# A change to a kernel

A Trainium2 kernel in Tile. Each change is traced through the code before it is run; then its result is given, and at the end why.

## The inputs

From the reference program:

~~~python
D_MODEL = 1024
BATCH = 1
SEQ = 1024
DEPTH = 1
RWKV_HEADS = 8
RWKV_HD = 64
RWKV_W = RWKV_HEADS * RWKV_HD
DECAY_LORA = 64
ICLR_LORA = 64
VRES_LORA = 32
GATE_LORA = 128
LNX_EPS = 64e-5
SB_HEADS = 8
SB_HD = 64
SB_W = SB_HEADS * SB_HD
SB_BLOCK = 128
MEM_LEN = 256
MEM_HEADS = 4
MEM_HD = 128
MEM_W = MEM_HEADS * MEM_HD
N_BRANCH = 3
BRANCH_W = 512
D_FF = 2816
CONV_W = 3
NORM_EPS = 1e-6
RWKV_SPLITS = (RWKV_W, RWKV_W, RWKV_W, DECAY_LORA, ICLR_LORA, GATE_LORA)
RWKV_COLS = sum(RWKV_SPLITS)
IN_COLS = RWKV_COLS + 3 * SB_W + MEM_W + N_BRANCH * D_MODEL
kernel_name = "hybrid_rwkv7_stickbreak_memxattn_convffn"
~~~

The reference program's inputs, by name, type and shape:

~~~text
x: float32 [1, 1024, 1024]
mem: float32 [1, 256, 1024]
norm1_g: float32 [1, 1024]
w_in: float32 [1, 1024, 6912]
shift_mu: float32 [1, 1792]
decay_w0: float32 [1, 512]
decay_w2: float32 [1, 64, 512]
iclr_a0: float32 [1, 512]
iclr_a2: float32 [1, 64, 512]
gate_g2: float32 [1, 128, 512]
k_k: float32 [1, 512]
k_a: float32 [1, 512]
r_k: float32 [1, 8, 64]
lnx_g: float32 [1, 512]
lnx_b: float32 [1, 512]
vres_v0: float32 [0, 512]
vres_v1: float32 [0, 512, 32]
vres_v2: float32 [0, 32, 512]
sb_q_norm_g: float32 [1, 64]
sb_k_norm_g: float32 [1, 64]
mem_norm_g: float32 [1, 1024]
w_mem_kv: float32 [1, 1024, 1024]
mem_q_norm_g: float32 [1, 128]
mem_k_norm_g: float32 [1, 128]
w_branch: float32 [1, 3, 512, 1024]
w_out: float32 [1, 1024, 1024]
norm2_g: float32 [1, 1024]
w_up: float32 [1, 1024, 5632]
conv_w: float32 [1, 3, 5632]
conv_b: float32 [1, 5632]
w_down: float32 [1, 2816, 1024]
~~~

## The kernel

This version passes the check below. Parts that the changes do not touch are left out, as marked.

~~~python
import itertools
import math
from contextlib import ExitStack
import numpy as np
import concourse.bass as bass
import concourse.tile as tile
from concourse import mybir
from concourse._compat import with_exitstack
F32 = mybir.dt.float32
F32R = mybir.dt.float32r
BF16 = mybir.dt.bfloat16
AF = mybir.ActivationFunctionType
# ... lines 13 to 41 left out
class Trunk:
    def __init__(self, ctx, tc, I, out):
        self.ctx, self.tc, self.nc, self.I, self.out = ctx, tc, tc.nc, I, out
        self.uid = 0
        self.pin = False
# ... lines 47 to 56 left out
    def par(self, name, i=0, n=1):
        o, _ = PCOLS[name]
        return self.params[:, o + i : o + i + n]
    def load_w(self, src):
        raw = self.pool_wt.tile([128, 1024], F32, name=self.nm("wr"), tag="wr", bufs=2)
# ... lines 62 to 67 left out
    def split_w(self, src):
        raw = self.load_w(src)
        hi = self.pool_wt.tile([128, 1024], F32R, name=self.nm("wh"), tag="wh", bufs=2)
        lo = self.pool_wt.tile([128, 1024], F32R, name=self.nm("wl"), tag="wl", bufs=2)
# ... lines 72 to 86 left out
    def pinned(self, ins):
        if self.pin:
            self.tc.keep_in_program_order(ins)
    def mmul(self, *a, **k):
        self.pinned(self.nc.tensor.matmul(*a, **k))
    def colsum(self, out, sq, ones, start=True, stop=True):
        for q in (0, 64):
            self.mmul(out[q : q + 64], sq[:, q : q + 64], ones, start=start, stop=stop)
    def setup(self):
# ... lines 96 to 101 left out
        self.pool_wt = E(tc.tile_pool(name="weights", bufs=2))
# ... lines 103 to 139 left out
    def startup(self):
        nc = self.nc
        self.xhi, self.xlo, sqs, ws = [], [], [], []
        first = (12, 13, 4)
        for k in range(8):
# ... lines 145 to 148 left out
            hi = self.pool_x.tile([128, 1024], F32R, name=f"xhi{k}")
            lo = self.pool_x.tile([128, 1024], F32R, name=f"xlo{k}")
# ... lines 151 to 154 left out
            if k < 6 and k % 2 == 0:
                if k < 4:
                    hi = self.pool_wt.tile([128, 1024], F32R, name=self.nm("wh"), tag="wh", bufs=2)
                    lo = self.pool_wt.tile([128, 1024], F32R, name=self.nm("wl"), tag="wl", bufs=2)
                else:
                    hi, lo = self.t4(dt=F32R), self.t4(dt=F32R)
                ws.append(self.split_raw(raww, hi, lo))
            sq = self.t4("qk")
# ... lines 163 to 205 left out
    def shifted(self, ti, tag, pp=None):
        nc = self.nc
        pp = pp or self.proj(self.I["w_in"][ti])
# ... lines 209 to 245 left out
    def shift_item(self, ti, out, name):
        w = self.split_w(self.I["w_in"][ti])
        yield
        pp = [self.ps("mm"), self.ps("mm")]
# ... lines 250 to 262 left out
    def rwkv_prep(self, p, krv, need):
# ... lines 264 to 266 left out
        halves = [slice(0, 512), slice(512, 1024)]
# ... lines 268 to 280 left out
        nc.scalar.activation(P, k, AF.Square, scale=self.par("k_k", p))
        kp = self.t4("qk")
        nc.scalar.activation(kp, a, AF.Identity, scale=self.par("k_a", p), bias=self.omka[:, p : p + 1])
# ... lines 284 to 300 left out
        nc.scalar.activation(P, cc, AF.Exp, scale=-EXPM, bias=self.offs[:, 0:1])
        pc = self.pc[p]
        nc.scalar.activation(pc, cc.rearrange("p (c s) -> p c s", c=NC)[:, :, 63], AF.Exp, scale=-EXPM)
        nc.scalar.activation(Q, cc, AF.Exp, scale=EXPM, bias=self.offs[:, 1:2])
# ... lines 305 to 384 left out
        nc.scalar.activation(g, g, AF.Copy, scale=self.par("lnx_g", p))
# ... lines 386 to 425 left out
    def stage2(self):
# ... lines 427 to 433 left out
        A, Y, W, S = (slice(o, o + 64) for o in range(0, 256, 64))
        Ls, VTs = {}, {}
        norm = iter(())
        def load(g, p, what="LV"):
            if "L" in what:
                last = (g * 4 + p) % 8 == 7
                Ls[g, p] = self.t4("it", n=1080)[:, :1024] if last else self.t4("at")
                nc.sync.dma_start(Ls[g, p], self.scr[p, g])
            if "V" in what and p % 2 == 0:
                V2 = self.t4("qk")
                for h2 in range(2):
                    nc.sync.dma_start(V2[hq[h2], h2 * 256 : h2 * 256 + 256], self.vd[p // 2, h2, g].rearrange("s c i -> s (c i)"))
                nc.sync.dma_start(V2[:, 512:768], self.td[p // 2, g].rearrange("h s p i -> (h s) (p i)"))
                for i in range(2):
                    VTs[g, p + i] = [V2[:, h2 * 256 + i * 128 : h2 * 256 + i * 128 + 128] for h2 in range(2)], V2[:, 512 + i * 128 : 640 + i * 128]
# ... lines 449 to 457 left out
        for c in range(NC):
# ... lines 459 to 502 left out
            if c % 4 == 3:
                for _ in norm:
                    pass
                norm = self.norm_quarter(c // 4)
# ... lines 507 to 509 left out
    def norm_quarter(self, i):
# ... lines 511 to 523 left out
        rs = self.small("hf", [128, 16], bufs=4)
        self.rsqrt(rs, vs, 16, 1.0 / 64, 64e-5)
        yield
        for gs in groups:
            for y, j in gs:
                nc.vector.tensor_scalar(y, y, nm[:, j : j + 1], rs[:, j : j + 1], ALU.add, ALU.mult)
            yield
    def group_norm(self):
# ... lines 532 to 536 left out
        for p in range(4):
# ... lines 538 to 545 left out
            nc.vector.tensor_tensor(y, gg, bg, ALU.add)
# ... lines 547 to 555 left out
    def sb_v(self):
# ... lines 557 to 559 left out
        def item(jg, kt):
            hi, lo = self.split_w(self.I["w_v"][kt])
# ... lines 562 to 564 left out
            def mm(kk, j):
# ... lines 566 to 568 left out
                for pi, (a, b) in enumerate(((self.xhi, hi), (self.xlo, hi), (self.xhi, lo))):
                    self.mmul(out[jg][j], a[k][:, js], b[:, w], start=(k == 0 and pi == 0), stop=(k == 7 and pi == 2))
            for i in range(4):
# ... lines 572 to 576 left out
                if kt == 3:
# ... lines 578 to 580 left out
                    nc.scalar.activation(raw[:, (jj % 2) * 512 : (jj % 2 + 1) * 512], out[jg][i], AF.Copy, scale=self.rsc[:, jj : jj + 1])
# ... lines 582 to 589 left out
    def differ(self):
# ... lines 591 to 595 left out
        for i, raw in enumerate(self.raw):
            v = self.t4("A")
            nc.sync.dma_start(v.rearrange("s (e c) -> s e c", e=2), self.vsd[i * 256 : i * 256 + 256].rearrange("(e s) c -> s e c", e=2))
            nc.vector.tensor_tensor(v, v, raw, ALU.subtract)
# ... lines 600 to 624 left out
    def proj_item(self, src, fin, hook={}):
        w = self.split_w(src)
# ... lines 627 to 650 left out
        for it in items:
# ... lines 652 to 658 left out
    def gate_item(self, b, d, hook={}, keep=None):
        nc = self.nc
        def fin(pp):
            g = self.t4()
            for h in range(2):
                nc.scalar.activation(g[:, h * 512 : (h + 1) * 512], pp[h], AF.Copy)
# ... lines 665 to 673 left out
    def sb_qk(self, p, out):
        nc = self.nc
        st = {}
        lo64, hi64 = slice(0, 64), slice(64, 128)
        def k_fin(pp):
            kr, sq = self.t4(), self.t4()
            for h in range(2):
                nc.scalar.activation(kr[:, h * 512 : (h + 1) * 512], pp[h], AF.Copy)
            nc.scalar.activation(sq, kr, AF.Square)
            st["k"] = sq, kr
        def k_ss():
            st["ex"] = self.expand_heads(self.head_norm(self.head_ss(st["k"][0]), 2, SBD, 1.0))
        def k_bc():
            kr = st["k"][1]
            bc = self.bcast_heads(st["ex"])
            for h in range(2):
                hs = slice(h * 512, (h + 1) * 512)
                nc.vector.scalar_tensor_tensor(kr[:, hs], kr[:, hs], self.par("sbk"), bc[h], ALU.mult, ALU.mult)
            st["K"] = [], []
        def k_split(i):
# ... lines 694 to 698 left out
            nc.scalar.activation(K[i][q], kr[q], AF.Copy)
            nc.scalar.activation(K[i][o], kr[q], AF.Copy)
            nc.vector.tensor_tensor(KL[i][q], kr[q], K[i][q].bitcast(F32), ALU.subtract)
            nc.vector.tensor_tensor(KL[i][o], kr[q], K[i][q].bitcast(F32), ALU.subtract)
        def q_fin(pp):
            qr, sq = self.t4(), self.t4()
            for h in range(2):
                nc.scalar.activation(qr[:, h * 512 : (h + 1) * 512], pp[h], AF.Copy)
            nc.scalar.activation(sq, qr, AF.Square)
            st["q"] = sq, qr
        def q_split(i):
            qr = st["q"][1]
            st.setdefault("S", []).append(self.t4("qk", F32R))
            S = st["S"][i]
            q, o = (lo64, hi64) if i == 0 else (hi64, lo64)
            g = self.par("sbq")[q]
            nc.scalar.activation(S[q], qr[q], AF.Copy, scale=g)
            nc.vector.scalar_tensor_tensor(S[o], qr[q], g, S[q].bitcast(F32), ALU.mult, ALU.subtract)
# ... lines 717 to 725 left out
    def sb_attn(self, qk, need):
        nc = self.nc
        units = [(p, half, h2, half * 4 + bb) for p in range(4) for h2 in range(2) for half in range(2) for bb in range(4)]
        st = {}
        def front(u):
# ... lines 731 to 733 left out
            W = (b + 1) * 128
            ts = slice(b * 128, (b + 1) * 128)
            sn = self.t4("at", n=1024)
            for w0 in range(0, W, 512):
                w1 = min(w0 + 512, W)
                pz = self.ps("g")
                self.mmul(pz[:, : w1 - w0], S[h2][:, ts], K[h2][:, w0:w1], start=True, stop=False)
                self.mmul(pz[:, : w1 - w0], S[h2][:, ts], KL[h2][:, w0:w1], start=False, stop=True)
                i = 2 * b + h2
                nc.scalar.activation(sn[:, w0:w1], pz[:, : w1 - w0], AF.Sigmoid, scale=nf[:, i : i + 1])
            st[u] = sn
        def weigh(u):
            W = (units[u][3] + 1) * 128
            sn = st[u]
            self.pinned(nc.vector.tensor_tensor_scan(sn[:, :W][:, ::-1], sn[:, :W][:, ::-1], self.smask[:, 1024 - W :][:, ::-1], 1.0, ALU.mult, ALU.max))
        def mid(u):
            b = units[u][3]
            W = (b + 1) * 128
            at, sn = self.t4("at"), st[u]
            st[u] = at
            for w0 in range(0, W, 512):
# ... lines 755 to 758 left out
                nc.scalar.activation(at[:, w0:w1], pt[:, : w1 - w0], AF.Copy)
        def back(u):
# ... lines 761 to 763 left out
                st["py"] = self.ps("mm")
            py = st["py"]
            ts = slice(b % 4 * 64, b % 4 * 64 + 128)
            for j in range(b + 2):
                vo = (j % 2) * 512 + p * 128 + h2 * 64
                for i, at in enumerate(ats):
                    if j <= b + i:
                        self.mmul(
                            py[i * 64 : i * 64 + 64, ts], self.v[j // 2][:, vo : vo + 64], at[:, j * 128 : (j + 1) * 128],
# ... lines 773 to 784 left out
        for u in range(len(units) + 4):
# ... lines 786 to 791 left out
            elif u < len(units):
# ... lines 793 to 800 left out
    def mem_kv(self):
        nc = self.nc
        mhi, mlo, sqs, st = [], [], [], {}
        def prep():
            i = len(sqs)
            raw, sq = self.t4(), self.t4()
            hi, lo = self.t4("qk", F32R), self.t4("qk", F32R)
            nc.sync.dma_start(raw, self.I["memT"][:, i * 1024 : (i + 1) * 1024])
            nc.scalar.activation(sq, raw, AF.Square)
            for kk in range(4):
                ks = slice(kk * 256, (kk + 1) * 256)
                g = self.par("memg", i * 4 + kk)
                nc.scalar.activation(hi[:, ks], raw[:, ks], AF.Copy, scale=g)
                nc.vector.scalar_tensor_tensor(lo[:, ks], raw[:, ks], g, hi[:, ks].bitcast(F32), ALU.mult, ALU.subtract)
            mhi.append(hi)
            mlo.append(lo)
            sqs.append(sq)
        def ss():
            pst = self.ps("g")
            for j in range(2):
                for k in range(8):
                    o = (k % 4) * 256 + j * 128
                    self.colsum(pst[:, j : j + 1], sqs[k // 4][:, o : o + 128], self.ones[:, 0:1], k == 0, k == 7)
# ... lines 824 to 831 left out
        def mv(kt):
# ... lines 833 to 846 left out
            if kt == 3:
                vm = self.t4()
                for j in range(2):
                    nc.scalar.activation(vm[:, j * 512 : (j + 1) * 512], pv[j], AF.Copy, scale=st["r"][0][:, j : j + 1])
                nc.scalar.dma_start(self.vmd, vm)
            yield
        def mk(h):
# ... lines 854 to 857 left out
            sq, kr = st["k"]
# ... lines 859 to 865 left out
            nc.scalar.activation(sq[:, hs], pk, AF.Square)
            nc.scalar.activation(kr[:, hs], pk, AF.Copy, scale=self.par("memk"))
            self.mk = sq, kr, *st["r"]
            yield
        return prep, ss, [mv(i) for i in range(4)], [mk(h) for h in range(4)]
    def mem_kss(self):
        nc = self.nc
        sq, kr, rm, rm2 = self.mk
        pst = self.ps("g")
        for h in range(4):
            for j in range(2):
                i = h * 2 + j
                self.colsum(pst[:, i : i + 1], sq[:, i * 128 : (i + 1) * 128], self.ones[:, 0:1])
# ... lines 879 to 888 left out
    def mem_kbc(self):
# ... lines 890 to 897 left out
        self.vm = self.t4("A")
        nc.sync.dma_start(self.vm, self.vmd)
        self.kx = [self.t4("A", F32R), self.t4("A", F32R)]
        nc.scalar.activation(self.kx[0], kr, AF.Copy)
        nc.vector.tensor_tensor(self.kx[1], kr, self.kx[0].bitcast(F32), ALU.subtract)
    def mem_q(self, h, out, hook):
        nc = self.nc
        st = []
        def fin(pp):
            sq = self.t4()
            qhi, qlo = self.t4("qk", F32R), self.t4("qk", F32R)
            for i in range(2):
                hs = slice(i * 512, (i + 1) * 512)
                nc.scalar.activation(qhi[:, hs], pp[i], AF.Copy, scale=self.par("memq"))
                nc.scalar.activation(sq[:, hs], pp[i], AF.Square)
                nc.vector.scalar_tensor_tensor(qlo[:, hs], pp[i], self.par("memq"), qhi[:, hs].bitcast(F32), ALU.mult, ALU.subtract)
            st.extend((sq, qhi, qlo))
        def ss():
            sq, qhi, qlo = st
            pst = self.ps("g")
            for j in range(8):
                self.colsum(pst[:, j : j + 1], sq[:, j * 128 : (j + 1) * 128], self.ones[:, 0:1])
            out.extend((qhi, qlo, self.head_norm(pst, 1, 128, 128 ** -0.5)))
        return self.proj_item(self.I["w_in"][26 + h], fin, hook), ss
    def mem_attn(self, mq, need):
# ... lines 923 to 925 left out
        def front(v):
# ... lines 927 to 931 left out
            for b2 in range(2):
# ... lines 933 to 942 left out
                for u in range(2):
                    o = (b2 * 2 + u) * 256
                    nc.scalar.activation(
                        e[:, o : o + 256], pz[:, u * 256 : (u + 1) * 256], AF.Exp, bias=nb[:, u : u + 1],
                        scale=f[:, fs.start + u : fs.start + u + 1], accum_out=sm[:, b2 * 2 + u : b2 * 2 + u + 1])
# ... lines 948 to 952 left out
        def mid(v):
            e, pT = es[v], self.t4("at")
            for j in range(2):
# ... lines 956 to 958 left out
                nc.scalar.activation(pT[:, j * 512 : (j + 1) * 512], pt, AF.Copy)
            es[v] = pT
        def back(v):
# ... lines 962 to 967 left out
            nc.scalar.activation(y, py, AF.Copy)
# ... lines 969 to 978 left out
    def split_y(self, ys, last=False):
# ... lines 980 to 982 left out
        else:
            hi = self.pool_a.tile([128, 4, 1024], F32R, name=self.nm("yhi"), tag="inst")
            his = [hi[:, k] for k in range(4)]
        out = []
        for hi, y in zip(his, ys):
            lo = self.t4("A", F32R)
            nc.scalar.activation(hi, y, AF.Copy)
            nc.vector.tensor_tensor(lo, y, hi.bitcast(F32), ALU.subtract)
            out.append((hi, lo))
# ... lines 992 to 1002 left out
    def branch_item(self, b, d, st, first):
# ... lines 1004 to 1009 left out
        if not first:
# ... lines 1011 to 1013 left out
        pp = [self.ps("mm"), self.ps("mm")]
        for k in range(4):
            self.branch_mm(d, st["w", d // 2], st["y"], pp, k)
# ... lines 1017 to 1021 left out
        for h in range(2):
            hs = slice(h * 512, (h + 1) * 512)
            nc.vector.tensor_tensor(g[:, hs], pp[h], g[:, hs], ALU.mult)
        if not first:
            nc.gpsimd.tensor_tensor(g, g, o, ALU.add)
        nc.gpsimd.dma_start(self.mrd[d], g)
        yield
    def branch(self, b, first):
        st = {}
        def load():
            st["y"] = self.load_y(b)
        items = []
        for d in range(8):
            if (b, d) not in self.stored:
                items.append(self.gate_item(b, d, keep=st))
            items.append(self.branch_item(b, d, st, first))
        return load, items
    def load_wo(self, k):
        slots = ["qk"] * 8 + ["at"] * 6 + ["it", "sp"]
        hl = [self.pool_l.tile([128, 1024], F32R, name="wo_sp", tag="sp", bufs=1) if s == "sp" else self.t4(s, F32R) for s in slots[2 * k : 2 * k + 2]]
        self.wo.append(self.split_raw(self.load_w(self.I["w_out"][k]), *hl))
    def branch_last(self):
# ... lines 1044 to 1046 left out
        mg = lambda name, shape: self.pool_l.tile(shape, F32R, name=name, tag="l4")
        self.mg0 = [[mg(f"mg0_{i}_{k}", [128, 2, 512]) for k in range(4)] for i in range(2)]
        self.mg1 = [[[mg(f"mg1_{i}_{t}_{k}", [128, 4, 256]) for k in range(2)] for t in range(2)] for i in range(2)]
        for d in range(8):
# ... lines 1051 to 1055 left out
            pp = [self.ps("mm"), self.ps("mm")]
            if d == 0:
                for i, (a, b) in enumerate(((0, 0), (1, 0), (0, 1))):
                    for k in range(4):
                        for h in range(2):
                            self.mmul(pp[h], w[a][:, k * 256 : k * 256 + 128], y[k][b][:, h * 512 : (h + 1) * 512],
                                      start=(i == 0 and k == 0), stop=(i == 2 and k == 3))
            else:
                for k in range(4):
                    self.branch_mm(d, w, y, pp, k)
            if d in (2, 3, 4, 5):
                self.load_wo(d - 2)
            for h in range(2):
                hs = slice(h * 512, (h + 1) * 512)
                nc.vector.tensor_tensor(g[:, hs], pp[h], g[:, hs], ALU.mult)
                nc.vector.tensor_tensor(g[:, hs], g[:, hs], o[:, hs], ALU.add)
                if h == 0:
                    parts = [[self.mg0[i][d // 2][:, d % 2] for i in range(2)] + [slice(0, 512)]]
                else:
                    parts = [[self.mg1[i][t][d // 4][:, d % 4] for i in range(2)] + [slice(512 + 256 * t, 768 + 256 * t)] for t in range(2)]
                for hi, lo, ts in parts:
                    nc.scalar.activation(hi, g[:, ts], AF.Copy)
                    nc.vector.tensor_tensor(lo, g[:, ts], hi.bitcast(F32), ALU.subtract)
    def out_proj(self):
# ... lines 1080 to 1084 left out
        raw1 = [self.t4("A").rearrange("p (k t) -> p k t", k=2) for _ in range(4)]
        def mm(tts, hooks={}):
            pp = [[self.ps("mm"), self.ps("mm")] for _ in tts]
            for k in range(8):
                for tt, o in zip(tts, pp):
                    if tt < 4:
                        w = [self.mg0[i][k // 2][:, k % 2, tt * 128 : (tt + 1) * 128] for i in range(2)]
                    else:
                        w = [self.mg1[i][tt // 2 - 2][k // 4][:, k % 4, (tt % 2) * 128 : (tt % 2 + 1) * 128] for i in range(2)]
                    self.mm3(o, w,
                             [[wo[k][i][:, n * 512 : (n + 1) * 512] for n in range(2)] for i in range(2)], k == 0, k == 7)
                for tt in hooks.get(k, ()):
                    late(tt)
            return pp
        def norm(tt, pp):
            x = self.t4()
            sq = self.t4() if tt < 7 else self.pool_l.tile([128, 1024], F32, name="sq7", tag="sp", bufs=1)
            nc.sync.dma_start(x, self.I["x"][tt * 128 : (tt + 1) * 128, :])
# ... lines 1103 to 1116 stand in the diff
                pt = self.ps("g")
                for kk in range(4):
                    k = kb * 4 + kk
                    self.transpose(pt[:, kk * 128 : (kk + 1) * 128], sq[:, k * 128 : (k + 1) * 128])
                for kk in range(4):
                    k = kb * 4 + kk
# ... lines 1123 to 1148 stand in the diff
            spread(tt, sqs.pop(tt))
            if tt == 3:
                for i in (0, 1):
                    operand(("11", "21")[i], self.pool_l, "l4")
                    split(("11", "21")[i], [halves(j)[i] for j in range(2)], nc.gpsimd)
            elif tt == 5:
                sums(0, 256)
            elif tt > 5:
                sums(128 * tt - 512, 128 * tt - 384)
        self.B, sqs = {}, {}
        t2 = [self.pool_wt.tile([128, 2, 512], F32, name=self.nm("t2"), tag="wr", bufs=2) for _ in range(2)]
        self.early = []
        l4 = lambda name, dt: self.pool_l.tile([128, 1024], dt, name=self.nm(name), tag="l4")
        def weights(m, tag):
            w = self.t4(tag)
            nc.sync.dma_start(w, self.I["w_up"][m])
            hi, lo = (self.pool_wt.tile([128, 1024], F32R, name=self.nm(t), tag=t, bufs=2) for t in ("wh", "wl"))
            self.early.append(self.split_raw(w, hi, lo))
            return w
        def weight_sums(w1):
            w2, s = l4("wsec", F32), l4("wsum", F32)
            nc.sync.dma_start(w2, self.I["w_up"][1])
            nc.gpsimd.tensor_tensor(s[:, :512], w2[:, :512], w2[:, 512:], ALU.add)
            nc.gpsimd.tensor_tensor(s[:, 512:], s[:, :512], w1[:, :512], ALU.subtract)
            self.early.append(self.split_raw(s, l4("wsh", F32R), l4("wsl", F32R)))
            nc.gpsimd.tensor_tensor(w2[:, :512], w1[:, :512], w2[:, :512], ALU.subtract)
            nc.gpsimd.tensor_tensor(s[:, 512:], w1[:, 512:], s[:, 512:], ALU.subtract)
            self.early += [w2, s]
# ... lines 1177 to 1194 stand in the diff
        operand("T1", self.pool_l, "l4")
        operand("T3", self.pool_r, "T3", bufs=4)
        operand("22", self.pool_r, "T22", bufs=4)
        src = {"T2": t2, "T1": [h[0] for h in raws], "T3": [h[2] for h in raws], "22": [h[3] for h in raws], "T4": [h[1] for h in raws]}
        inst = self.pool_a.tile([128, 8, 512], F32, name="gall", tag="inst")
        g_all, sa = inst[:, 0:4], inst[:, 4:8]
        side = {1: "11", 2: "21", 3: "22", 4: "T4", 5: "T1", 6: "T2", 7: "T3"}
        pairs = [(o + 2 * f, f, o > 0) for f in range(NF // 2) for o in (0, NF)]
        W, st = {}, {}
        def load(n):
            if n < len(pairs):
                tag, m = ("rw", pairs[n][0]) if n % 2 == 0 else ("wr", pairs[n][0])
                pool = self.pool_r if n % 2 == 0 else self.pool_wt
                W[n] = [pool.tile([128, 1024], F32, name=self.nm(tag), tag=tag, bufs=2) for _ in range(2)]
                for i in range(2):
                    nc.sync.dma_start(W[n][i], self.I["w_up"][m + i])
        def hl(src, pool, tags, n=1024):
            hi, lo = (pool.tile([128, n], F32R, name=self.nm(t), tag=t, bufs=16 if t == "l4" else 2) for t in tags)
            nc.scalar.activation(hi, src, AF.Copy)
            nc.gpsimd.tensor_tensor(lo, src, hi.bitcast(F32), ALU.subtract)
            return hi, lo
        L, R = slice(0, 512), slice(512, 1024)
        def prep1(n):
            w = self.early[4 * n] if n < 2 else hl(W[n][0], self.pool_wt, ("wh", "wl"))
            st[n, 1], st[n, 2] = [[x[:, c] for x in w] for c in (L, R)]
        def prep2(n):
            if n == 0:
                w = self.early[1]
            else:
                w1, w2 = W[n]
                s = self.t4("it")
                st[n, "s"] = s
                nc.gpsimd.tensor_tensor(s[:, L], w2[:, L], w2[:, R], ALU.add)
                nc.gpsimd.tensor_tensor(s[:, R], s[:, L], w1[:, L], ALU.subtract)
                w = hl(s, self.pool_l, ("l4", "l4"))
            st[n, 5], st[n, 6] = [[x[:, c] for x in w] for c in (L, R)]
        def prep3(n):
            if n == 0:
                w2, s4 = self.early[2], self.early[3][:, R]
            else:
                w1, w2 = W.pop(n)
                s = st.pop((n, "s"))
                s4 = self.pool_r.tile([128, 552], F32, name=self.nm("s4"), tag="s4", bufs=1)[:, :512]
                nc.gpsimd.tensor_tensor(w2[:, L], w1[:, L], w2[:, L], ALU.subtract)
                nc.gpsimd.tensor_tensor(s4, w1[:, R], s[:, R], ALU.subtract)
            w = hl(w2, self.pool_wt, ("wh", "wl"))
            st[n, 7], st[n, 4] = [[x[:, c] for x in w] for c in (L, R)]
            if n:
                st[n, 3] = hl(s4, self.pool_l, ("l4", "l4"), 512)
        def product(n, i, bank, first, last):
            w, b = st.pop((n, i)), self.B[side[i]]
            for k in range(4):
                ks = slice(k * 128, (k + 1) * 128)
                for pi, (u, v) in enumerate(((0, 0), (0, 1), (1, 0))):
                    self.mmul(
                        bank, w[u][:, ks], b[v][k // 2][:, k % 2], start=(first and k == 0 and pi == 0),
                        stop=(k == 3 and pi == 2), skip_group_check=not first)
        def bank():
            return self.ps("mm")
        def u_tile(scalar=False):
            u = self.r4("u", n=1026)
            if scalar:
                nc.scalar.activation(u[:, 0:2], self.ones[:, 0:2], AF.Copy, scale=0.0)
            else:
                self.pinned(nc.vector.memset(u[:, 0:2], 0.0))
            return u
        L2, R2 = slice(2, 514), slice(514, 1026)
        def conv_half(n, i, u, sg, h):
            m = pairs[n][0] + i
            c = self.ps("g")
            nc.scalar.activation(c, u[:, 2 + h * 512 : 514 + h * 512], AF.Identity, scale=self.par("cw2", m), bias=self.par("cb", m))
            nc.vector.scalar_tensor_tensor(c, u[:, 1 + h * 512 : 513 + h * 512], self.par("cw1", m), c, ALU.mult, ALU.add)
            nc.vector.scalar_tensor_tensor(c, u[:, h * 512 : 512 + h * 512], self.par("cw0", m), c, ALU.mult, ALU.add)
# ... lines 1268 to 1273 left out
        def conv(n, i, u):
            sg = None if pairs[n][2] else self.pool_l.tile([128, 2, 512], F32, name=self.nm("sg"), tag="sp", bufs=1)
            for h in range(2):
                conv_half(n, i, u, sg, h)
        def act_sums(f, late):
            a11, a21, a12, a22 = (g_all[:, j] for j in range(4))
            tt = lambda o, x, y, op: self.pinned(nc.vector.tensor_tensor(o, x, y, op))
            if not late:
                tt(sa[:, 0], a21, a22, ALU.add)
                tt(sa[:, 1], sa[:, 0], a11, ALU.subtract)
                for j, src in ((0, a11), (1, a12), (3, a22)):
                    nc.scalar.dma_start(self.actd[f, j], src)
            else:
                tt(sa[:, 2], a11, a21, ALU.subtract)
                tt(sa[:, 3], a12, sa[:, 1], ALU.subtract)
                nc.scalar.dma_start(self.actd[f, 2], sa[:, 3])
                nc.scalar.dma_start(self.actd[f, 4:7].rearrange("i p t -> p i t"), sa[:, 0:3])
        def step(n, i):
            if i == 1:
# ... lines 1293 to 1299 stand in the diff
                u = st[n, "u1"] = u_tile(n < 2)
                nc.scalar.activation(u[:, L2], A, AF.Copy)
            elif i == 5:
                C = st[n, "C"] = bank()
                product(n, 5, C, True, True)
            elif i == 6:
                Bk = st[n, "B"] = bank()
                product(n, 6, Bk, True, True)
                if (n, "u1") not in st:
                    st[n, "u1"] = u_tile()
                self.pinned(nc.vector.tensor_tensor(st[n, "u1"][:, R2], Bk, st[n, "p1"], ALU.add))
                if n and pairs[n - 1][2]:
                    act_sums(pairs[n - 1][1], True)
            elif i == 7:
                Bk = st.pop((n, "B"))
                product(n, 7, Bk, False, True)
                v = st[n, "u2"] = u_tile()
                nc.vector.tensor_tensor(v[:, L2], Bk, st.pop((n, "p1")), ALU.add)
                nc.vector.tensor_tensor(v[:, R2], st[n, "C"], v[:, L2], ALU.add)
            elif i == 40:
                Dk = st[n, "D"] = bank()
                product(n, 4, Dk, True, True)
            elif i in (4, 41):
                if i == 4:
                    step(n, 40)
                Dk = st.pop((n, "D"))
                v = st[n, "u2"]
                nc.vector.tensor_tensor(v[:, L2], v[:, L2], Dk, ALU.subtract)
                if n + 1 < len(pairs):
                    conv(n, 1, st.pop((n, "u2")))
            elif i == 3:
                C = st.pop((n, "C"))
                product(n, 3, C, False, True)
                u = st.pop((n, "u1"))
                nc.vector.tensor_tensor(u[:, R2], C, u[:, R2], ALU.add)
                if n + 1 == len(pairs):
                    conv(n, 1, st.pop((n, "u2")))
                conv(n, 0, u)
                if pairs[n][2]:
                    act_sums(pairs[n][1], False)
                    if n + 1 == len(pairs):
                        act_sums(pairs[n][1], True)
        def u1_first(n):
            A = st.pop((n, "A"))
# ... lines 1344 to 1376 stand in the diff
        for n in range(1, len(pairs)):
            order = (6, 5, 40, 7, 41, 3) if n == 1 else (1, 5, 6, 2, 7, 4, 3)
            nxt = n + 1
            more = nxt < len(pairs)
            for i in order:
                if i == 2:
                    u1_first(n)
                else:
                    step(n, i)
                if not more:
                    continue
                if i == 5:
                    load(nxt + 1)
                if i == (6 if n > 1 else 5):
                    prep2(nxt)
                if i == (2 if n > 1 else 7):
                    prep1(nxt)
                if i == 3:
                    prep3(nxt)
    def down_phase(self):
# ... lines 1397 to 1402 left out
        p1, q = keep[:, 0:4], keep[:, 4:8]
# ... lines 1404 to 1406 left out
        def t_sums(f):
            w1 = self.r4("u", n=1026)
            w2 = self.pool_wt.tile([128, 1024], F32, name=self.nm("wr"), tag="wr", bufs=2)
            nc.sync.dma_start(w1[:, :1024], self.I["w_down"][2 * f])
            nc.sync.dma_start(w2[:, :512], self.I["w_down"][2 * f + 1, :, 512:1024])
            T[f] = self.pool_l.tile([128, 2, 512], F32, name=self.nm("dT"), tag="l4")
            self.pinned(nc.vector.tensor_tensor(T[f][:, 0], w1[:, 512:1024], w1[:, 0:512], ALU.subtract))
            self.pinned(nc.vector.tensor_tensor(T[f][:, 1], w2[:, :512], T[f][:, 0], ALU.subtract))
        def prep(s):
            i, f = steps[s]
            if s in (2, 3):
                raw = self.pool_l.tile([128, 1024], F32, name=self.nm("draw"), tag="l4")
# ... lines 1419 to 1423 left out
            if i in blocks:
                k, n = blocks[i]
                nc.sync.dma_start(w, self.I["w_down"][2 * f + k, :, n * 512 : (n + 1) * 512])
                if i in (4, 7):
                    self.pinned(nc.vector.tensor_tensor(w, T[f][:, 1], w, ALU.subtract))
            else:
                w = T[f][:, i - 5]
            A = self.pool_r.tile([128, 2, 512], F32R, name=self.nm("da"), tag="T3", bufs=4)
            Wt = self.pool_r.tile([128, 2, 512], F32R, name=self.nm("dw"), tag="T2", bufs=4)
            self.pinned(nc.scalar.activation(A[:, 0], a, AF.Copy))
            self.pinned(nc.scalar.activation(Wt[:, 0], w, AF.Copy))
            self.pinned(nc.vector.tensor_tensor(A[:, 1], a, A[:, 0].bitcast(F32), ALU.subtract))
            nc.gpsimd.tensor_tensor(Wt[:, 1], w, Wt[:, 0].bitcast(F32), ALU.subtract)
            ready[s] = A, Wt
        def residual(half, n, tt):
            return self.x2d[half * 4 + tt, :, n * 512 : (n + 1) * 512]
        def xtiles(half, n):
            t = [self.t4("it").rearrange("p (k t) -> p k t", k=2),
                 self.pool_l.tile([128, 2, 512], F32, name=self.nm("dx"), tag="sp", bufs=1)]
# ... lines 1443 to 1446 left out
        def put(half, n, tt, src):
            row = half * 4 + tt
            self.pinned(nc.scalar.dma_start(self.out[0, row * 128 : (row + 1) * 128, n * 512 : (n + 1) * 512], src))
        puts, sums = [], []
        add = lambda o, a, b, op=ALU.add: self.pinned(nc.vector.tensor_tensor(o, a, b, op))
        def complete():
            for half, n, x, terms in sums:
                for tt in range(4):
                    for y in terms:
                        add(x[tt], x[tt], y[tt])
                    puts.append((half, n, tt, x[tt]))
            sums.clear()
# ... lines 1459 to 1462 left out
        def drain(i, banks):
            if i in (5, 7, 4):
                h, n = {5: (0, 1), 7: (1, 1), 4: (1, 0)}[i]
                qs = [[q[:, tt] for tt in range(4)]] if i == 7 else []
                sums.append((h, n, xtiles(h, n), qs + [U]))
            for tt, p in enumerate(banks):
                if i == 1:
                    self.pinned(nc.scalar.activation(p1[:, tt], p, AF.Copy))
                elif i == 3:
                    self.pinned(nc.scalar.activation(q[:, tt], p, AF.Copy))
                elif i == 6:
                    add(U[tt], p, p1[:, tt])
                elif i == 5:
                    add(q[:, tt], p, q[:, tt], ALU.subtract)
                    add(U[tt], p, U[tt])
                elif i == 7:
                    add(U[tt], p, p1[:, tt])
                elif i == 4:
                    add(U[tt], U[tt], p, ALU.subtract)
                elif i == 2:
                    add(p1[:, tt], p, p1[:, tt])
                    puts.append((0, 0, tt, p1[:, tt]))
        def last_residual():
            for tt in range(4):
                nc.sync.dma_start(q[:, tt], residual(0, 0, tt))
                self.pinned(nc.vector.tensor_tensor(p1[:, tt], p1[:, tt], q[:, tt], ALU.add))
        ahead = 3
        self.pin = False
        for s in range(ahead):
            prep(s)
        self.pin = True
        banks = {"mm": [], "g": []}
        for s, (i, f) in enumerate(steps):
# ... lines 1496 to 1498 left out
            A, Wt = ready.pop(s)
            for tt in range(4):
                tl = slice(tt * 128, (tt + 1) * 128)
                for pi, (u, v) in enumerate(((0, 0), (0, 1), (1, 0))):
                    self.mmul(banks[tag][tt], A[:, u, tl], Wt[:, v], start=(f == 0 and pi == 0 and i not in (5, 7)),
# ... lines 1504 to 1510 left out
            elif f == 3:
# ... lines 1512 to 1519 left out
        it = iter(main)
# ... lines 1521 to 1528 left out
    def run(self):
# ... lines 1530 to 1532 left out
        self.pool_x = sx.enter_context(tc.tile_pool(name="xp", bufs=1))
        self.pool_a = sr.enter_context(tc.tile_pool(name="ap", bufs=1, side="right"))
        self.bufs_w = {"w4": 3, "A": 4, "qk": 8, "at": 7, "ys": 1, "it": 1}
# ... lines 1536 to 1543 left out
        self.pin = True
# ... lines 1545 to 1557 left out
        mark = lambda name: lambda: marks.add(name)
# ... lines 1559 to 1600 left out
        self.pin = False
        sx.close()
        self.pool_l = sl.enter_context(tc.tile_pool(name="l4", bufs=16))
        self.branch_last()
        sums = self.out_proj()
        sw.close()
        self.bufs_r = {"u": 3, "p1": 2}
        self.pool_r = sr.enter_context(tc.tile_pool(name="ff", bufs=2, side="right", reuse_waits="tile"))
        self.up_phase(*sums)
# ... lines 1610 to 1612 left out
def layout(inputs):
# ... lines 1614 to 1618 left out
    par = np.concatenate([
# ... lines 1620 to 1636 left out
    tiles = lambda w, n: w.reshape(8, 128, n, 128).transpose(2, 1, 0, 3).reshape(n, 128, 1024)
    rows = lambda w: w.reshape(4, 2, 128, 512).transpose(0, 2, 1, 3).reshape(4, 128, 1024)
    wkv = g["w_mem_kv"][0]
    return {
# ... lines 1641 to 1643 left out
        "params": f(par),
# ... lines 1645 to 1657 left out
def build(nc, arrays):
    I = {k: nc.dram_tensor(f"in_{k}_dram", a.shape, mybir.dt.from_np(a.dtype), kind="ExternalInput").ap() for k, a in arrays.items()}
# ... lines 1660 to 1670 left out
~~~

## The check

Each version is built for the chip and then run in the instruction-level simulator with its race detector on. The run must end, and the outputs must be finite and agree with the reference within bounds. A version can fail by a data race, a semaphore race, a deadlock, NaN or inf, wrong values, a read of memory that it has not written, or a refusal by the build. The simulator fills memory that was never written with NaN and refuses most reads of bytes that still belong to an earlier tile. Tile gives a tile its slot at its first write; tiles of one tag take their slots in the order in which the code first writes them, while other ready work may be reordered; a deadlock over slots is found when the kernel is built.

## Change 1, to the kernel above

~~~diff
--- before.py
+++ after.py
@@ -1103,14 +1103,13 @@
             ss = self.small("ss2", [128, 2])
             for n in range(2):
                 ns = slice(n * 512, (n + 1) * 512)
-                nc.vector.tensor_tensor(x[:, ns], pp[n], x[:, ns], ALU.add)
-                nc.scalar.activation(sq[:, ns], x[:, ns], AF.Square, accum_out=ss[:, n : n + 1])
+                self.pinned(nc.vector.tensor_tensor(x[:, ns], pp[n], x[:, ns], ALU.add))
+                self.pinned(nc.scalar.activation(sq[:, ns], x[:, ns], AF.Square, accum_out=ss[:, n : n + 1]))
             nc.scalar.dma_start(self.x2d[tt], x)
             rs = self.small("rs2", [128, 1])
-            nc.vector.tensor_tensor(rs, ss[:, 0:1], ss[:, 1:2], ALU.add)
+            self.pinned(nc.vector.tensor_tensor(rs, ss[:, 0:1], ss[:, 1:2], ALU.add))
             self.rsqrt(rs, rs, 1, 1.0 / D, 1e-6)
-            nc.scalar.activation(sq, x, AF.Copy, scale=rs)
-            return sq
+            return sq, lambda: self.pinned(nc.scalar.activation(sq, x, AF.Copy, scale=rs))
         def spread(tt, sq):
             tl = slice((tt % 4) * 128, (tt % 4 + 1) * 128)
             for kb in range(2):
@@ -1123,26 +1122,32 @@
                     dst = raw0[:, k, tl] if tt < 4 else raw1[k // 2][:, k % 2, tl]
                     src = pt[:, kk * 128 : (kk + 1) * 128]
                     if kk < 2:
-                        nc.scalar.activation(dst, src, AF.Copy, scale=self.par("g2", k))
+                        self.pinned(nc.scalar.activation(dst, src, AF.Copy, scale=self.par("g2", k)))
                     else:
-                        nc.vector.tensor_scalar(dst, src, self.par("g2", k), None, ALU.mult)
+                        self.pinned(nc.vector.tensor_scalar(dst, src, self.par("g2", k), None, ALU.mult))
         def halves(j):
             return [raw0[:, 2 * j : 2 * j + 2], raw0[:, 4 + 2 * j : 6 + 2 * j], raw1[j], raw1[2 + j]]
         def sums(t0, t1):
             ts = slice(t0, t1)
+            tt = lambda *a: self.pinned(nc.vector.tensor_tensor(*a, ALU.subtract))
             for j in range(2):
                 b11, b21, b12, b22 = (x[:, :, ts] for x in halves(j))
-                nc.vector.tensor_tensor(b11, b12, b11, ALU.subtract)
-                nc.vector.tensor_tensor(t2[j][:, :, ts], b22, b11, ALU.subtract)
+                tt(b11, b12, b11)
+                tt(t2[j][:, :, ts], b22, b11)
             for j in range(2):
                 b11, b21, b12, b22 = (x[:, :, ts] for x in halves(j))
-                nc.vector.tensor_tensor(b12, b22, b12, ALU.subtract)
-                nc.vector.tensor_tensor(b21, t2[j][:, :, ts], b21, ALU.subtract)
-        def split(name, src, eng, ts=slice(0, 512)):
+                tt(b12, b22, b12)
+                tt(b21, t2[j][:, :, ts], b21)
+        def high(name, src, ts=slice(0, 512)):
+            for j in range(2):
+                self.pinned(nc.scalar.activation(self.B[name][0][j][:, :, ts], src[j][:, :, ts], AF.Copy))
+        def low(name, src, eng, ts=slice(0, 512)):
             for j in range(2):
                 hi, lo = self.B[name][0][j][:, :, ts], self.B[name][1][j][:, :, ts]
-                nc.scalar.activation(hi, src[j][:, :, ts], AF.Copy)
                 self.pinned(eng.tensor_tensor(lo, src[j][:, :, ts], hi.bitcast(F32), ALU.subtract))
+        def split(*a):
+            high(*a[:2], *a[3:])
+            low(*a)
         def operand(name, pool, tag, **kw):
             self.B[name] = [[pool.tile([128, 2, 512], F32R, name=f"B{name}_{i}_{j}", tag=tag, **kw) for j in range(2)] for i in range(2)]
         def late(tt):
@@ -1177,18 +1182,21 @@
         first = mm((0, 1))
         w1 = weights(0, "at")
         for tt in range(2):
-            sqs[tt] = norm(tt, first[tt])
+            sqs[tt], scale = norm(tt, first[tt])
+            scale()
         for tt in range(2, 8):
+            self.pin = tt == 7
             pp = mm((tt,), {3: (0,), 6: (1,)} if tt == 2 else {4: (tt - 1,)})[0]
             if tt == 5:
                 weight_sums(w1)
             if tt == 7:
                 weights(NF, "qk")
-            sqs[tt] = norm(tt, pp)
-        return [halves(j) for j in range(2)], t2, operand, split, late
+            sqs[tt], scale = norm(tt, pp)
+            scale()
+        return [halves(j) for j in range(2)], t2, operand, high, low, late, scale
     def r4(self, tag="r4", dt=F32, n=1024):
         return self.pool_r.tile([128, n], dt, name=self.nm(tag), tag=tag, bufs=self.bufs_r[tag])
-    def up_phase(self, raws, t2, operand, split, late):
+    def up_phase(self, raws, t2, operand, high, low, late, scale):
         nc = self.nc
         old, new = slice(0, 384), slice(384, 512)
         operand("T2", self.pool_r, "T2", bufs=4)
@@ -1293,7 +1301,10 @@
                 A = st[n, "A"] = bank()
                 product(n, 1, A, True, True)
                 p1 = st[n, "p1"] = self.r4("p1", n=512)
-                nc.scalar.activation(p1, A, AF.Copy)
+                if n < 2:
+                    self.pinned(nc.vector.tensor_copy(p1, A))
+                else:
+                    nc.scalar.activation(p1, A, AF.Copy)
             elif i == 2:
                 A = st.pop((n, "A"))
                 product(n, 2, A, False, True)
@@ -1344,33 +1355,43 @@
             product(n, 2, A, False, True)
             u = st[n, "u1"]
             nc.scalar.activation(u[:, L2], A, AF.Copy)
-        def parts(name, eng):
-            for ts in (old, new):
-                split(name, src[name], eng, ts)
+        hi = lambda name, ts: high(name, src[name], ts)
+        lo = lambda name, ts, eng=nc.vector: low(name, src[name], eng, ts)
         self.pin = True
         prep1(0)
         prep1(1)
-        split("T2", src["T2"], nc.vector, old)
-        split("22", src["22"], nc.gpsimd, old)
+        hi("T2", old)
+        hi("22", old)
+        lo("22", old, nc.gpsimd)
         step(0, 1)
+        lo("T2", old)
         step(1, 1)
         late(7)
-        split("T2", src["T2"], nc.vector, new)
-        split("22", src["22"], nc.gpsimd, new)
+        hi("22", new)
+        lo("22", new, nc.gpsimd)
+        hi("T1", old)
+        hi("T2", new)
+        lo("T2", new)
         load(1)
         prep2(0)
-        parts("T1", nc.vector)
+        hi("T1", new)
+        for ts in (old, new):
+            lo("T1", ts)
         step(0, 2)
         step(1, 2)
         prep3(0)
-        parts("T3", nc.vector)
+        for ts in (old, new):
+            hi("T3", ts)
+            lo("T3", ts)
         operand("T4", self.pool_a, "A", bufs=4)
-        split("T4", src["T4"], nc.vector)
-        st[0, 3] = hl(self.early[3][:, R], self.pool_l, ("l4", "l4"), 512)
+        hi("T4", slice(0, 512))
+        lo("T4", slice(0, 512))
         for i in (6, 5, 7, 4, 3):
             step(0, i)
             if i == 5:
                 prep2(1)
+            if i == 7:
+                st[0, 3] = hl(self.early[3][:, R], self.pool_l, ("l4", "l4"), 512)
             if i == 4:
                 load(2)
         prep3(1)
~~~

### Trace

1. The hunks in order.
- `norm`: the adds, squares, `ss` sum and final scale become pinned. The scale of `sq` moves into a returned lambda.
- `spread`: its PSUM copies are pinned.
- `sums`: its subtractions are pinned. `split` becomes `high` (scalar) plus `low` (chosen engine).
- The `out_proj` loop: `self.pin = tt == 7`, `sqs[tt], scale = norm(...)`, `scale()`, and seven returned values.
- The `up_phase` signature.
- Step 1 for n < 2: `p1` is copied by the vector engine from the PSUM bank.
- The `up_phase` opening: splits of T2, 22, T1, T3 and T4 are reordered, tags `T2`, `T22`, `l4`, `T3`, `A`.
- `st[0, 3] = hl(..., ("l4", "l4"), 512)` moves from before the loop `for i in (6, 5, 7, 4, 3)` to after its step 7, which is also after `prep2(1)`.

2. Does each `sq` get its scale exactly once? For tt = 0 and 1, `norm` is followed by `scale()`. The same holds for tt = 2 to 7. The lambda closes over the `sq`, `x` and `rs` of its own call. `up_phase` receives `scale`, and no changed line calls it again. `late(tt)` for tt = 2 runs in the k == 4 hook of tt = 3, after the `scale()` of tt = 2. This closes. Seven values are returned and seven parameters are taken.

3. Names and arguments. `split("11", [...], nc.gpsimd)` gives `a[:2]` = name and src, and `a[3:]` empty, so `high` and `low` both use `slice(0, 512)`. In `sums`, the local `tt` takes three operands and appends `ALU.subtract`. `low(name, src[name], eng, ts)` matches its definition. The default `eng=nc.vector` is evaluated inside `up_phase`, where `nc` is bound. These close.

4. `self.pinned(nc.vector.tensor_copy(p1, A))`: `A` is an fp32 PSUM bank and `p1` an F32 SBUF tile. The Trainium skill lets VectorE read PSUM. `product(n, 2, A, False, True)` writes the bank later, and Tile orders the two by tile access. `step(n, 1)` still precedes `step(n, 2)` for n = 0 and 1. This closes.

5. Data order of the new splits. `old` is columns 0 to 384 and `new` is 384 to 512. `hi("T2", old)` and `hi("22", old)` come before `late(7)`, as the old splits did. The `new` parts come after it, when `sums(384, 512)` has run. `hi("T1", old)` is also after `late(7)`. T2's high and low parts for both ranges precede the first step 6. T1 is complete before `step(0, 5)`, and T3 and T4 before steps 7 and 4. Each `low` follows its own `high`. This closes.

6. The `l4` pool before `up_phase`. `tc.tile_pool(name="l4", bufs=16)` gives 16 slots.
- `mg0` takes 2 x 4 = 8 and `mg1` takes 2 x 2 x 2 = 8, so all 16 are used.
- `mg0` serves tt < 4. After tt = 3 its 8 slots are free, and operands 11 and 21 take them in `late(3)`, at 4 tiles each.
- The `mg1` tiles with t = 0 serve tt = 4 and 5. Their 4 slots go to `wsec`, `wsum`, `wsh` and `wsl` in `weight_sums`, called after the matmuls of tt = 5.
- The `mg1` tiles with t = 1 serve tt = 6 and 7. Their 4 slots go to operand T1.

At `prep2(0)` and beyond the 16 slots are 11 (4), 21 (4), T1 (4), `wsec`, `wsum`, `wsh`, `wsl`. The first twelve stay live for the whole phase, since `side` maps products 1, 2 and 5 to them for every n. Four slots remain to circulate.

7. Who frees the four?
- `wsec` is `self.early[2]`. Its last reader is `hl(w2, ...)` in `prep3(0)`, so it is free before the loop.
- `wsh` and `wsl` are `self.early[1]`, read as `st[0, 5]` and `st[0, 6]`. They are free after steps 6 and 5 of n = 0.
- `wsum` is `self.early[3]`. Its last readers are the two instructions of the moved `hl`: the activation that writes `hi`, and `nc.gpsimd.tensor_tensor(lo, src, hi.bitcast(F32), ALU.subtract)`.

8. The old order, counted. `st[0, 3]` hi takes the slot of `wsec`. Its lo waits for one of `wsh` or `wsl`, which steps 6 and 5 free without needing lo. The lo instruction is unpinned, so it may wait. Once it has run, `wsum` is free. The two tiles of `prep2(1)` then take the remaining one of `wsh`/`wsl` and the slot of `wsum`. Four slots suffice.

9. The new order, counted. In the loop, i = 6 and i = 5 run, then `prep2(1)` executes `w = hl(s, self.pool_l, ("l4", "l4"))`. Its hi and lo take two of the three free slots (`wsec`, `wsh`, `wsl`). Step 7 runs, then the moved `hl`. Its hi takes the third. Where does its lo go? The circulating tiles are then `wsum`, the hi and lo of `prep2(1)`, and the new hi. That is 4 of 4, with 12 operand tiles beside them. The new lo would be a 17th live tile.

10. Can any of the sixteen be freed before that lo is written?
- `wsum` is the lo instruction's own `src`, so it cannot be released before that instruction has run.
- The new hi is read by the same instruction, and by product 3.
- The `prep2(1)` tiles are `st[1, 5]` and `st[1, 6]`. They are read by steps 6 and 5 of n = 1, whose matmuls come after `step(0, 3)` in the code. `mmul` pins them while `self.pin` is True. `step(0, 3)` runs `product(0, 3)`, which reads the new lo.
- Operands 11, 21 and T1 have readers in later n, behind the same pinned matmul.

The cycle is: lo write → slot → its own completion, or the n = 1 matmuls → product (0, 3) → lo write.

11. Could the two requests swap? Tiles of one tag are first written in code order, and `prep2(1)` stands before the moved line. `n=512` does not help, because tiles of a tag share slots sized to the largest one. `prep3(1)` requests more `l4` tiles only afterwards. So the cycle holds on every schedule.

12. Remaining places. The added pinning at tt = 7 orders instructions in code order. `split_raw` and `transpose` are left out, so whether they pin is unseen. The `wh`/`wl` order is unchanged: `early[0]`, `early[4]`, then `prep3(0)` after `step(0, 2)` has released the first pair. Operand T4 in tag `A` comes after T3, as before.

13. Weighing. The re-signatured functions, the split order and the new PSUM copy all close. The moved `hl` asks for a 17th `l4` slot while its own source holds one and the rest wait behind a pinned matmul that needs it. This is certain and does not depend on timing. The forecast is a deadlock over slots, found when the kernel is built.

Verdict before the run: it deadlocks (chance of passing: 4 in 100).

### Result

The version deadlocked.

~~~text
DeadlockException: Deadlock detected!
Tile rw_1784_11113 (needed by I-11115, InstDMACopy from kernel.py::1218) is waiting for a slot of tag 'rw' of pool 'ff' (bufs=2); all of that tag's slots are held by rw_1751_10923, rw_1752_10924.
Tile draw_2274_14231 (needed by I-14233, InstDMACopy from kernel.py::1447) is waiting for a slot of tag 'T22' of pool 'ff' (bufs=4); all of that tag's slots are held by B22_0_0_10703, B22_0_1_10704, B22_1_0_10705, B22_1_1_10706.
Tile l4_1746_10893 (needed by I-10895, InstTensorTensor from kernel.py::1222) is waiting for a slot of tag 'l4' of pool 'l4' (bufs=16); all of that tag's slots are held by B11_0_0_10356, B11_0_1_10357, B11_1_0_10358, B11_1_1_10359, B21_0_0_10364, B21_0_1_10365, B21_1_0_10366, B21_1_1_10367, BT1_0_0_10695, BT1_0_1_10696, BT1_1_0_10697, BT1_1_1_10698, l4_1742_10872, l4_1743_10873, l4_1745_10892, wsum_1699_10474.
Tile s4_1776_11074 (needed by I-11076, InstTensorTensor from kernel.py::1247) is waiting for a slot of tag 's4' of pool 'ff' (bufs=1); all of that tag's slots are held by s4_1756_10953.
Tile wr_1809_11269 (needed by I-11271, InstDMACopy from kernel.py::1218) is waiting for a slot of tag 'wr' of pool 'weights' (bufs=2); all of that tag's slots are held by wr_1763_10991, wr_1764_10992.
Tile it_1788_11137 (needed by I-11138, InstTensorTensor from kernel.py::1235) is waiting for a slot of tag 'it' of pool 'ap' (bufs=1); all of that tag's slots are held by it_1765_10995.
Tile wh_1777_11077 (needed by I-11079, InstActivation from kernel.py::1221) is waiting for a slot of tag 'wh' of pool 'weights' (bufs=2); all of that tag's slots are held by wh_1757_10956, wh_1770_11031.
If the tiles on a line above must be live at the same time, raise bufs= for their tag or give some of them another tag.
  line 1689, in kernel: build(nc, arrays)
  line 1682, in build: with tile.TileContext(nc) as tc, ExitStack() as ctx:
~~~

## Trying a fix

Steps 9 to 11 found it: `l4_1746_10893` is the moved `hl`'s lo, and `l4_1742_10872`, `l4_1743_10873`, `l4_1745_10892` and `wsum_1699_10474` hold the four circulating slots. A repair must request that lo before `prep2(1)`; delaying `prep2(1)` keeps the moved line after step 7.

~~~diff
--- before.py
+++ after.py
@@ -1389,8 +1389,7 @@
         for i in (6, 5, 7, 4, 3):
             step(0, i)
-            if i == 5:
-                prep2(1)
             if i == 7:
                 st[0, 3] = hl(self.early[3][:, R], self.pool_l, ("l4", "l4"), 512)
+                prep2(1)
             if i == 4:
                 load(2)
~~~

After step 5 the slots of `wsec`, `wsh` and `wsl` can be free. The moved `hl` takes two of them, its lo releases `wsum`, and `prep2(1)` takes the last two: 12 + 4 = 16. `prep3(1)` then reuses the pair that product 3 of n = 0 releases. `prep2(1)` still precedes n = 1, and no other tag's request order changes. The risk is a race or wrong value in the reordered splits, hidden so far because the build never finished; that seems small. Chance of passing: 88 in 100.

The patched version passed the check.

The run confirms that requesting the lo ahead of `prep2(1)` cures the deadlock; the patched version was not run on a chip. The moved `hl` stays after step 7, and only an earlier place for `prep2(1)` is given up. Calling both before step 7, `hl` first, is another place to mend by the same count. "A repair must request that lo before `prep2(1)`" is too strong: the message also offers more `bufs=` or another tag.

## Why change 1 failed

First writes of one tag keep code order, so a tile that waits for a slot also holds back every later tile of its tag. The cycle closes when the instruction waiting for a slot is itself the last reader that would release one, and the readers of the other holders stand behind its result. In the passing kernel the call stood before the loop, ahead of `prep2(1)`, so its lo could wait for a slot that step 5 frees without needing it.

On a chip. The build stops while the instructions are being ordered, so no program exists and nothing reaches a chip.

The trace in hindsight. The forecast was right. Steps 6 to 11 decided it, with step 9 naming the 17th tile and step 10 closing the cycle. The patched version passed with only the place of `prep2(1)` changed, which bears this out. Step 12 left open whether `split_raw` and `transpose` pin their instructions, as those lines are left out. The results do not settle that, and the cycle does not need it.

To carry over. When a call that takes tiles of a shared tag is moved behind another taker, recount the live tiles at each first write. Check for each holder of a slot whether its release needs the instruction that waits, be it by data, by pinning or by the order of first writes. With `wsum` here the waiting instruction is itself the last reader.
